# TensorE warm-up matmuls and placement of the RMS row copy in the value projection's prologue

A Trainium2 kernel in Tile, reviewed for correctness before it was run.

## The reference

~~~python
import jax, jax.numpy as jnp
from jax import lax
import numpy as np
D_MODEL = 1024
BATCH = 1
SEQ = 128
DEPTH = 2
DEC_BATCH = 1
DEC_SEQ = 256
PAST_LEN = 128
GRID_W = 64
N_MIXERS = 2
N_ATTN_LAYERS = (DEPTH + 1) // 2
N_GMLP_LAYERS = DEPTH // 2
N_HEADS = 16
HEAD_DIM = D_MODEL // N_HEADS
NA_ROWS = 8
NA_COLS = 16
Q_BLOCK = 128
CHUNK = 128
GMLP_WIDTH = 2 * D_MODEL
GMLP_GROUPS = 16
GMLP_GROUP_DIM = GMLP_WIDTH // GMLP_GROUPS
FFN_DIM = 2816
CONV_W = 3
EPS = 1e-6
kernel_name = 'hybrid_natten_gmlp_diffusion_step'
def rmsnorm(x, g):
    xf = x.astype(jnp.float32)
    y = xf * lax.rsqrt(jnp.mean(xf * xf, axis=-1, keepdims=True) + EPS)
    return (y * g.astype(jnp.float32)).astype(x.dtype)
def layernorm(x, g):
    xf = x.astype(jnp.float32)
    xc = xf - jnp.mean(xf, axis=-1, keepdims=True)
    y = xc * lax.rsqrt(jnp.mean(xc * xc, axis=-1, keepdims=True) + EPS)
    return (y * g.astype(jnp.float32)).astype(x.dtype)
def adaln(cond, w_ada, b_ada):
    mod = jax.nn.silu(cond) @ w_ada + b_ada
    return jnp.split(mod[:, None, :], 6, axis=-1)
def modulate(h, shift, scale):
    return h * (1 + scale) + shift
def qkv_proj(h, w_qkv):
    B, T, _ = h.shape
    qkv = (h @ w_qkv).reshape(B, T, 3, N_HEADS, HEAD_DIM)
    qkv = jnp.transpose(qkv, (2, 0, 3, 1, 4))
    return qkv[0], qkv[1], qkv[2]
def merge_heads(o):
    B, H, T, Dh = o.shape
    return jnp.transpose(o, (0, 2, 1, 3)).reshape(B, T, H * Dh)
def context_attention(q, k, v):
    B, H, S, Dh = q.shape
    nb = S // Q_BLOCK
    scale = HEAD_DIM ** -0.5
    qb = jnp.moveaxis(q.reshape(B, H, nb, Q_BLOCK, Dh), 2, 0)
    def block(qi):
        s = jnp.einsum('bhqd,bhkd->bhqk', qi, k).astype(jnp.float32) * scale
        p = jax.nn.softmax(s, axis=-1).astype(v.dtype)
        return jnp.einsum('bhqk,bhkd->bhqd', p, v)
    o = lax.map(block, qb)
    return jnp.moveaxis(o, 0, 2).reshape(B, H, S, Dh)
def neighbourhood_attention(q, k, v, k_ctx, v_ctx, rpb):
    B, H, T, Dh = q.shape
    rows = T // GRID_W
    kh = min(NA_ROWS, rows)
    n_win = kh * NA_COLS
    scale = HEAD_DIM ** -0.5
    qg = q.reshape(B, H, rows, GRID_W, Dh)
    kg = k.reshape(B, H, rows, GRID_W, Dh)
    vg = v.reshape(B, H, rows, GRID_W, Dh)
    r_idx = jnp.arange(rows)
    row_start = jnp.clip(r_idx - kh // 2, 0, rows - kh)
    cols = jnp.arange(GRID_W)
    col_start = jnp.clip(cols - NA_COLS // 2, 0, GRID_W - NA_COLS)
    col_idx = col_start[:, None] + jnp.arange(NA_COLS)[None, :]
    col_off = col_idx - cols[:, None] + (NA_COLS - 1)
    def row_block(args):
        q_r, r, rs = args
        k_blk = lax.dynamic_slice_in_dim(kg, rs, kh, axis=2)
        v_blk = lax.dynamic_slice_in_dim(vg, rs, kh, axis=2)
        k_win = k_blk[:, :, :, col_idx, :]
        v_win = v_blk[:, :, :, col_idx, :]
        row_off = rs + jnp.arange(kh) - r + (NA_ROWS - 1)
        bias = jnp.transpose(rpb[:, row_off][:, :, col_off], (0, 2, 1, 3))
        s_win = (jnp.einsum('bhqd,bhiqjd->bhqij', q_r, k_win).astype(jnp.float32) * scale
                 + bias.astype(jnp.float32)).reshape(B, H, GRID_W, n_win)
        s_ctx = jnp.einsum('bhqd,bhcd->bhqc', q_r, k_ctx).astype(jnp.float32) * scale
        p = jax.nn.softmax(jnp.concatenate([s_win, s_ctx], axis=-1), axis=-1).astype(v.dtype)
        p_win = p[..., :n_win].reshape(B, H, GRID_W, kh, NA_COLS)
        p_ctx = p[..., n_win:]
        return (jnp.einsum('bhqij,bhiqjd->bhqd', p_win, v_win)
                + jnp.einsum('bhqc,bhcd->bhqd', p_ctx, v_ctx))
    o = lax.map(row_block, (jnp.moveaxis(qg, 2, 0), r_idx, row_start))
    return jnp.moveaxis(o, 0, 2).reshape(B, H, T, Dh)
def chunk_gmlp(h, w_in, g_v, w_s, b_s, w_out):
    B, T, _ = h.shape
    nc = T // CHUNK
    z = jax.nn.gelu(h @ w_in)
    u, vv = jnp.split(z, 2, axis=-1)
    vv = layernorm(vv, g_v).reshape(B, nc, CHUNK, GMLP_GROUPS, GMLP_GROUP_DIM)
    mixed = jnp.einsum('gpq,bnqgc->bnpgc', w_s, vv) + jnp.transpose(b_s)[:, :, None]
    return (u * mixed.reshape(B, T, GMLP_WIDTH)) @ w_out
def conv_ffn(h, w_up, w_conv, b_conv, w_down):
    T = h.shape[1]
    a = h @ w_up
    pad = CONV_W // 2
    ap = jnp.pad(a, ((0, 0), (pad, pad), (0, 0)))
    a = sum(ap[:, j:j + T] * w_conv[j] for j in range(CONV_W)) + b_conv
    g, val = jnp.split(a, 2, axis=-1)
    return (jax.nn.silu(g) * val) @ w_down
def setup_inputs(seed: int = 0) -> dict:
    key = jax.random.key(seed)
    ks = jax.random.split(key, 24)
    D, E, F, G = D_MODEL, GMLP_WIDTH, FFN_DIM, GMLP_GROUPS
    nrm = jax.random.normal
    return {
        'x_prompt': nrm(ks[0], (BATCH, SEQ, D), jnp.float32),
        'x_sample': nrm(ks[1], (DEC_BATCH, DEC_SEQ, D), jnp.float32),
        'cache_k': nrm(ks[2], (DEC_BATCH, N_ATTN_LAYERS, N_HEADS, PAST_LEN, HEAD_DIM), jnp.float32),
        'cache_v': nrm(ks[3], (DEC_BATCH, N_ATTN_LAYERS, N_HEADS, PAST_LEN, HEAD_DIM), jnp.float32),
        'c': nrm(ks[4], (DEC_BATCH, D), jnp.float32),
        'c_ctx': nrm(ks[5], (D,), jnp.float32),
        'w_ada': nrm(ks[6], (DEPTH, D, 6 * D), jnp.float32) * D ** -0.5,
        'b_ada': nrm(ks[7], (DEPTH, 6 * D), jnp.float32) * 0.01,
        'norm_mix_g': 1.0 + 0.02 * nrm(ks[8], (DEPTH, D), jnp.float32),
        'norm_ffn_g': 1.0 + 0.02 * nrm(ks[9], (DEPTH, D), jnp.float32),
        'norm_final_g': 1.0 + 0.02 * nrm(ks[10], (D,), jnp.float32),
        'w_qkv': nrm(ks[11], (N_ATTN_LAYERS, D, 3 * D), jnp.float32) * D ** -0.5,
        'w_attn_out': nrm(ks[12], (N_ATTN_LAYERS, D, D), jnp.float32) * D ** -0.5,
        'rpb': 0.2 * nrm(ks[13], (N_ATTN_LAYERS, N_HEADS, 2 * NA_ROWS - 1, 2 * NA_COLS - 1), jnp.float32),
        'w_gmlp_in': nrm(ks[14], (N_GMLP_LAYERS, D, 2 * E), jnp.float32) * D ** -0.5,
        'g_gmlp_v': 1.0 + 0.02 * nrm(ks[15], (N_GMLP_LAYERS, E), jnp.float32),
        'w_spatial': nrm(ks[16], (N_GMLP_LAYERS, G, CHUNK, CHUNK), jnp.float32) * CHUNK ** -0.5,
        'b_spatial': 1.0 + 0.01 * nrm(ks[17], (N_GMLP_LAYERS, G, CHUNK), jnp.float32),
        'w_gmlp_out': nrm(ks[18], (N_GMLP_LAYERS, E, D), jnp.float32) * E ** -0.5,
        'w_ffn_up': nrm(ks[19], (DEPTH, D, 2 * F), jnp.float32) * D ** -0.5,
        'w_ffn_conv': nrm(ks[20], (DEPTH, CONV_W, 2 * F), jnp.float32) * CONV_W ** -0.5,
        'b_ffn_conv': 0.01 * nrm(ks[21], (DEPTH, 2 * F), jnp.float32),
        'w_ffn_down': nrm(ks[22], (DEPTH, F, D), jnp.float32) * F ** -0.5,
    }
def reference(x_prompt, x_sample, cache_k, cache_v, c, c_ctx, w_ada, b_ada, norm_mix_g,
              norm_ffn_g, norm_final_g, w_qkv, w_attn_out, rpb, w_gmlp_in, g_gmlp_v,
              w_spatial, b_spatial, w_gmlp_out, w_ffn_up, w_ffn_conv, b_ffn_conv, w_ffn_down):
    x = x_prompt
    ks_new, vs_new = [], []
    for l in range(DEPTH):
        sm, cm, gm, sf, cf, gf = adaln(c_ctx[None, :], w_ada[l], b_ada[l])
        h = modulate(rmsnorm(x, norm_mix_g[l]), sm, cm)
        j = l // N_MIXERS
        if l % N_MIXERS == 0:
            q, k, v = qkv_proj(h, w_qkv[j])
            mix = merge_heads(context_attention(q, k, v)) @ w_attn_out[j]
            ks_new.append(k)
            vs_new.append(v)
        else:
            mix = chunk_gmlp(h, w_gmlp_in[j], g_gmlp_v[j], w_spatial[j], b_spatial[j], w_gmlp_out[j])
        x = x + gm * mix
        h = modulate(rmsnorm(x, norm_ffn_g[l]), sf, cf)
        x = x + gf * conv_ffn(h, w_ffn_up[l], w_ffn_conv[l], b_ffn_conv[l], w_ffn_down[l])
    y_prompt = rmsnorm(x, norm_final_g)
    state_k = jnp.stack(ks_new, axis=1)
    state_v = jnp.stack(vs_new, axis=1)
    x = x_sample
    for l in range(DEPTH):
        sm, cm, gm, sf, cf, gf = adaln(c, w_ada[l], b_ada[l])
        h = modulate(rmsnorm(x, norm_mix_g[l]), sm, cm)
        j = l // N_MIXERS
        if l % N_MIXERS == 0:
            q, k, v = qkv_proj(h, w_qkv[j])
            o = neighbourhood_attention(q, k, v, cache_k[:, j], cache_v[:, j], rpb[j])
            mix = merge_heads(o) @ w_attn_out[j]
        else:
            mix = chunk_gmlp(h, w_gmlp_in[j], g_gmlp_v[j], w_spatial[j], b_spatial[j], w_gmlp_out[j])
        x = x + gm * mix
        h = modulate(rmsnorm(x, norm_ffn_g[l]), sf, cf)
        x = x + gf * conv_ffn(h, w_ffn_up[l], w_ffn_conv[l], b_ffn_conv[l], w_ffn_down[l])
    y_sample = rmsnorm(x, norm_final_g)
    return (y_prompt, y_sample, state_k, state_v)
_drawn_inputs = setup_inputs
def setup_inputs(seed=0):
    import zlib
    import numpy as np
    out = dict(_drawn_inputs(seed))
    spreads = {}
    factors = {'norm_mix_g': 3.261,
     'norm_ffn_g': 2.982,
     'norm_final_g': 24.02,
     'rpb': 22.872,
     'g_gmlp_v': 186.898,
     'b_spatial': 200.0,
     'b_ffn_conv': 7.213,
     'cache_k': 8.0,
     'cache_v': 8.0}
    for name, (base, spread) in spreads.items():
        noise = np.random.default_rng([zlib.crc32(name.encode()), seed]).standard_normal(out[name].shape)
        drawn = base * np.exp(spread * noise) if base else spread * noise
        out[name] = __import__('jax').numpy.asarray(drawn.astype(out[name].dtype))
    for name, factor in factors.items():
        out[name] = (out[name] * factor).astype(out[name].dtype)
    return out
~~~

## The kernel before

This version passed the check below.

~~~python
from contextlib import ExitStack
import concourse.bass as bass
import concourse.tile as tile
from concourse import mybir
from concourse.masks import make_identity
from concourse._compat import with_exitstack
F32 = mybir.dt.float32
F32R = mybir.dt.float32r
BF16 = mybir.dt.bfloat16
AF = mybir.ActivationFunctionType
ALU = mybir.AluOpType
AX = mybir.AxisListType
P = 128
D = 1024
KD = D // P
NPR = 128
NSA = 256
NT = NPR + NSA
GROUPS = ((0, 0, NPR), (1, NPR, NT))
HD = 64
NPAIR = 8
E2 = 2048
NG = 16
FF = 2816
KF = FF // P
EPS = 1e-6
NEG = -1e30
SM, CM, GM, SF, CF, GF = range(6)
O_MIXG, O_FFNG, O_FIN, O_GV, O_CW, O_CB = 0, 16, 32, 40, 56, 320
NPRM = 408
ADA_BUFS = 4
@with_exitstack
def backbone(ctx: ExitStack, tc: tile.TileContext, xT_in, cond_in, condr_in, b_ada_in, prm_in,
             ckT_in, cv_in, wsT_in, bs_in, rpb_in, w_ada, w_ada0, w_adaT, w_qk, w_v, w_o, w_gu, w_gv,
             w_gout, w_up, w_down, yT_out, skT_out, sv_out):
    nc = tc.nc
    PSUM = bass.MemoryType.PSUM
    cst = ctx.enter_context(tc.tile_pool(name="cst", bufs=1))
    stg = ctx.enter_context(tc.tile_pool(name="stg", bufs=3))
    whp = ctx.enter_context(tc.tile_pool(name="whp", bufs=5))
    wlp = ctx.enter_context(tc.tile_pool(name="wlp", bufs=5))
    adp = ctx.enter_context(tc.tile_pool(name="adp", bufs=ADA_BUFS))
    hp = ctx.enter_context(tc.tile_pool(name="hp", bufs=1))
    tmp = ctx.enter_context(tc.tile_pool(name="tmp", bufs=1))
    ps_mm = ctx.enter_context(tc.tile_pool(name="ps_mm", bufs=3, space=PSUM))
    ps_sc = ctx.enter_context(tc.tile_pool(name="ps_sc", bufs=2, space=PSUM))
    ps_ta = ctx.enter_context(tc.tile_pool(name="ps_ta", bufs=1, space=PSUM))
    ps_tb = ctx.enter_context(tc.tile_pool(name="ps_tb", bufs=1, space=PSUM))
    ps_ad = ctx.enter_context(tc.tile_pool(name="ps_ad", bufs=1, space=PSUM))
    def bank(pool):
        return pool.tile([P, 512], F32, name="bank", tag="bank")
    cond = cst.tile([P, KD, 2], F32, name="cond")
    nc.gpsimd.dma_start(cond, cond_in)
    xp = [cst.tile([P, 2, NT], F32, name=f"x{k}") for k in range(0, KD, 2)]
    x = [xp[k // 2][:, k % 2, :] for k in range(KD)]
    for k in range(KD // 2):
        nc.sync.dma_start(xp[k], xT_in[:, 2 * k:2 * k + 2, :])
    zero = cst.tile([P, 1], F32, name="zero")
    nc.vector.memset(zero, 0.0)
    nc.scalar.activation(zero, zero, AF.Silu)
    cond_s = cst.tile([P, KD, 32], F32, name="cond_s")
    nc.vector.memset(cond_s, 0.0)
    nc.scalar.activation(cond_s[:, :, 0:2], cond, AF.Silu)
    ident = cst.tile([P, P], F32, name="ident")
    make_identity(nc, ident)
    ones = cst.tile([P, P], F32, name="ones")
    nc.vector.memset(ones, 1.0)
    warm = bank(ps_ad)
    for _ in range(18):
        nc.tensor.matmul(warm[:, :P], ones, ones, start=True, stop=True)
    mhalf = cst.tile([P, 4], F32, name="mhalf")
    nc.vector.memset(mhalf, -0.5)
    def col(o):
        return prm[:, o:o + 1]
    def load(src, ahead=0):
        a, b = src.shape[1], src.shape[2]
        n = a * b
        st = stg.tile([P, 1024], F32, name="st", tag="st")
        hi = whp.tile([P, 1024], F32R, name="hi", tag="hi")
        nc.sync.dma_start(st[:, :n].rearrange("p (a b) -> p a b", b=b), src)
        lo = wlp.tile([P, 1024], F32R, name="lo", tag="lo")
        with tc.high_priority(ahead):
            nc.scalar.copy(hi[:, :n], st[:, :n])
            nc.vector.tensor_tensor(lo[:, :n], st[:, :n], hi[:, :n].bitcast(F32), ALU.subtract)
        return (hi[:, :n].rearrange("p (a b) -> p a b", b=b),
                lo[:, :n].rearrange("p (a b) -> p a b", b=b))
    def mac(out, a, b, start, stop):
        nc.tensor.matmul(out, a[0], b[0], start=start, stop=False)
        nc.tensor.matmul(out, a[0], b[1], start=False, stop=False)
        nc.tensor.matmul(out, a[1], b[0], start=False, stop=stop)
    def split(hi, lo, src):
        nc.scalar.copy(hi, src)
        nc.vector.tensor_tensor(lo, src, hi.bitcast(F32), ALU.subtract)
    mods = [cst.tile([P, 6, KD, 2], F32, name=f"mod{l}") for l in range(2)]
    def gain(l, pc, ks):
        g = (O_MIXG if pc == CM else O_FFNG) + 8 * l
        n = ks.stop - ks.start
        nc.vector.scalar_tensor_tensor(
            mods[l][:, pc, ks], mods[l][:, pc, ks], 1.0,
            prm[:, g + ks.start:g + ks.stop].unsqueeze(2).to_broadcast([P, n, 2]),
            ALU.add, ALU.mult)
    def ada_load(f, pool):
        w = []
        for hf in range(2):
            st = pool.tile([P, D], F32, name="adw", tag="adw")
            w.append(st.rearrange("p (a b) -> p a b", b=256))
            nc.sync.dma_start(w[hf], w_ada0[f, hf])
        return w
    w_first = ada_load(0, adp)
    b_ada = cst.tile([P, 2, 48], F32, name="b_ada")
    nc.sync.dma_start(b_ada, b_ada_in)
    prm = cst.tile([P, NPRM], F32, name="prm")
    nc.sync.dma_start(prm, prm_in)
    def ada_block(f, w, tpool=ps_tb):
        pa = bank(ps_ad)
        for kk in range(4):
            for hf in range(2):
                for q in range(2):
                    j = 2 * hf + q
                    tc.keep_in_program_order(
                        nc.tensor.matmul(pa[32 * j:32 * j + 32, 0:P], cond_s[:, 4 * hf + kk, :],
                                         w[hf][:, kk, P * q:P * q + P], start=(kk == 0),
                                         stop=(kk == 3), tile_position=(0, 32 * j)))
        sb = tmp.tile([P, 256], F32, name="ada_sb", tag="ada_sb")
        nc.scalar.copy(sb[:, :P], pa[:, :P])
        tp = bank(tpool)
        nc.tensor.transpose(tp[:, :P], sb[:, :P], ident)
        t = tp[:, :P].rearrange("p (h q r) -> p h q r", h=2, r=32)
        m = mods[0][:, 0:2, f]
        nc.vector.tensor_tensor(m, t[:, 0, :, 0:2],
                                b_ada[:, 0, 0:16].rearrange("p (q k) -> p q k", q=2)[:, :, f]
                                .unsqueeze(2).to_broadcast([P, 2, 2]), ALU.add)
        nc.vector.tensor_tensor(m, m, t[:, 1, :, 0:2], ALU.add)
        gain(0, CM, slice(f, f + 1))
    class Ada:
        def __init__(self):
            order = [(0, GM), (0, SF), (0, CF)]
            self.todo = [(l, pc, k) for l, pc in order for k in range(KD)]
            self.ready = []
            self.pa = self.done = None
        def load(self, n):
            for _ in range(n):
                if len(self.ready) == ADA_BUFS:
                    return
                l, pc, k = self.todo.pop(0)
                t = adp.tile([P, D], F32, name="adw", tag="adw")
                nc.sync.dma_start(t, w_ada[k * P:(k + 1) * P, (pc - GM) * D:(pc - GM + 1) * D])
                self.ready.append((l, pc, k, t))
        def run(self, n):
            for _ in range(n):
                if not self.ready:
                    self.load(1)
                self.one(*self.ready.pop(0))
        def one(self, l, pc, k, t):
            self.flush()
            if k == 0:
                self.pa = bank(ps_ad)
            for j in range(4):
                nc.tensor.matmul(self.pa[32 * j:32 * j + 32, 0:256], cond_s[:, k, :],
                                 t[:, 256 * j:256 * j + 256], start=(k == 0),
                                 stop=(k == KD - 1), tile_position=(0, 32 * j))
            if k == KD - 1:
                sb = tmp.tile([P, 256], F32, name="ada_sb", tag="ada_sb")
                nc.scalar.copy(sb, self.pa[:, 0:256])
                self.done = (l, pc, sb)
        def flush(self):
            if self.done is None:
                return
            l, pc, sb = self.done
            self.done = None
            tp = bank(ps_tb)
            for b in range(2):
                nc.tensor.transpose(tp[:, b * P:(b + 1) * P], sb[:, b * P:(b + 1) * P], ident)
            m = mods[l][:, pc]
            nc.vector.tensor_tensor(
                m.rearrange("p (j b) c -> p j b c", b=2),
                tp[:, 0:256].rearrange("p (b j r) -> p j b r", b=2, r=32)[:, :, :, 0:2],
                b_ada[:, l, pc * 8:pc * 8 + 8].rearrange("p (j b) -> p j b", b=2)
                .unsqueeze(3).to_broadcast([P, 4, 2, 2]), ALU.add)
            if pc == CF:
                gain(l, pc, slice(0, KD))
    ada = Ada()
    class AdaV:
        def __init__(self):
            self.cs = self.junk = None
            def both(l, p, q):
                return [(l, pc, k) for k in range(KD) for pc in (p, q)]
            def one(l, p):
                return [(l, p, k) for k in range(KD)]
            self.todo = (both(1, SM, CM)[:8]
                         + [t for k in range(KD) for t in ((0, GF, k), both(1, SM, CM)[8 + k])]
                         + one(1, GM) + both(1, SF, CF) + one(1, GF))
        def start(self, pool):
            self.cs = [pool.tile([P, D], F32, name=f"cs{c}") for c in range(2)]
            self.junk = pool.tile([P, D], BF16, name="junk")
            for c in range(2):
                nc.sync.dma_start(self.cs[c], condr_in[c:c + 1, :].partition_broadcast(P))
                nc.scalar.activation(self.cs[c], self.cs[c], AF.Silu)
        def run(self, n):
            for _ in range(n):
                l, pc, k = self.todo.pop(0)
                t = adp.tile([P, D], F32, name="adw", tag="adw")
                nc.sync.dma_start(t, w_adaT[l, pc, k])
                m = mods[l][:, pc, k]
                for c in range(2):
                    tc.keep_in_program_order(nc.vector.tensor_tensor_reduce(
                        self.junk, t, self.cs[c], 1.0, 0.0, ALU.mult, ALU.add, m[:, c:c + 1]))
                nc.vector.tensor_scalar(m, m, b_ada[:, l, pc * 8 + k:pc * 8 + k + 1], None, ALU.add)
                if pc in (CM, CF):
                    gain(l, pc, slice(k, k + 1))
    ada_v = AdaV()
    def mod(l, pc, k, c):
        return mods[l][:, pc, k, c:c + 1]
    sq = {}
    def square(k, tag="t384"):
        if k == 0:
            sq["acc"] = tmp.tile([P, NT], F32, name="sqacc", tag="sqacc")
            nc.scalar.activation(sq["acc"], x[k], AF.Square)
            return
        t = tmp.tile([P, NT], F32, name="t384", tag=tag, bufs=2 if tag == "t384" else 1)
        nc.scalar.activation(t, x[k], AF.Square)
        if k < KD - 1:
            nc.vector.tensor_tensor(sq["acc"], sq["acc"], t, ALU.add)
        else:
            sq["last"] = t
    def sums(pin=False):
        ss = bank(ps_tb)
        for i, src in enumerate((sq["acc"], sq["last"])):
            for b in range(3):
                mm = nc.tensor.matmul(ss[:, 2 * b:2 * b + 2], src[:, b * P:(b + 1) * P], ones[:, 0:2],
                                 start=(i == 0 and b == 0), stop=(i == 1 and b == 2))
                if pin:
                    tc.keep_in_program_order(mm)
        return ss
    def rms(ss=None, pin=False):
        if ss is None:
            ss = sums()
        v = tmp.tile([P, 4], F32, name="rv", tag="rv", bufs=2)
        r = rsqrt(ss[:, 0:6].rearrange("p (b c) -> p b c", c=2)[:, :, 0], v[:, 0:3], 1.0 / D)
        R = bank(ps_tb)
        for b in range(3):
            mm = nc.tensor.matmul(R[:, b * P:(b + 1) * P], r[:, b:b + 1].to_broadcast([P, P]), ident,
                                  start=True, stop=True)
            if pin and b == 0:
                tc.keep_in_program_order(mm)
        return R
    def rsqrt(src, v, scale):
        n = v.shape[1]
        nc.vector.tensor_scalar(v, src, scale, EPS, ALU.mult, ALU.add)
        y = tmp.tile([P, 4], F32, name="ry", tag="ry", bufs=2)[:, :n]
        nc.gpsimd.tensor_tensor(y, v, mhalf[:, :n], ALU.pow)
        t = tmp.tile([P, 4], F32, name="rt", tag="rt", bufs=2)[:, :n]
        nc.vector.tensor_tensor(t, y, y, ALU.mult)
        nc.vector.scalar_tensor_tensor(t, t, -0.5, v, ALU.mult, ALU.mult)
        r = tmp.tile([P, 4], F32, name="rr", tag="rr", bufs=2)[:, :n]
        nc.vector.scalar_tensor_tensor(r, t, 1.5, y, ALU.add, ALU.mult)
        return r
    hhi = hp.tile([P, KD, NT + 2], F32R, name="hhi")
    hlo = hp.tile([P, KD, NT + 2], F32R, name="hlo")
    def modulated(l, shift, scale, k, R):
        u = tmp.tile([P, NT], F32, name="t384", tag="t384", bufs=2)
        for c, a, b in GROUPS:
            nc.vector.scalar_tensor_tensor(u[:, a:b], x[k][:, a:b], mod(l, scale, k, c),
                                           R[:, a:b], ALU.mult, ALU.mult)
            nc.scalar.activation(hhi[:, k, a:b], u[:, a:b], AF.Identity,
                                 bias=mod(l, shift, k, c))
            nc.vector.scalar_tensor_tensor(hlo[:, k, a:b], u[:, a:b], mod(l, shift, k, c),
                                           hhi[:, k, a:b].bitcast(F32),
                                           ALU.add, ALU.subtract)
    def early(nxt, k):
        l, shift, scale = nxt
        split(hhi[:, k, NT:], hlo[:, k, NT:], mods[l][:, shift, k])
        for c, a, b in GROUPS:
            g = mod(l, scale, k, c)
            nc.scalar.activation(hhi[:, k, a:b], x[k][:, a:b], AF.Copy, scale=g)
            nc.vector.scalar_tensor_tensor(hlo[:, k, a:b], x[k][:, a:b], g,
                                           hhi[:, k, a:b].bitcast(F32), ALU.mult, ALU.subtract)
    def norm_first(nxt, units):
        w = [load(u) for u in units]
        Rp = rms()
        R = tmp.tile([P, NT], F32, name="R0", tag="R0")
        nc.scalar.copy(R, Rp[:, :NT])
        ps = [bank(q) for q in (ps_mm, ps_mm, ps_sc, ps_ta)[:len(w)]]
        for k in range(KD):
            for wi, p in zip(w, ps):
                mac(p[:, :NT + 2], wsel(wi, k, slice(0, P)), h(k, slice(0, NT + 2)),
                    k == 0, k == KD - 1)
        for k in range(KD):
            modulated(*nxt, k, R)
        return ps, R
    def late(ps, R, wkp):
        t = wkp.tile([P, NT], F32, name="lt", tag="lt")
        c = wkp.tile([P, 2], F32, name="lc", tag="lc")
        nc.vector.tensor_tensor(t, ps[:, :NT], R, ALU.mult)
        nc.vector.tensor_copy(c, ps[:, NT:NT + 2])
        return t, c
    def h(k, s=slice(0, NT)):
        return hhi[:, k, s], hlo[:, k, s]
    def residual(l, gate, m, ps, nxt=None):
        for c, a, b in GROUPS:
            nc.vector.scalar_tensor_tensor(x[m][:, a:b], ps[:, a:b], mod(l, gate, m, c),
                                           x[m][:, a:b], ALU.mult, ALU.add)
        square(m)
        if nxt is not None:
            early(nxt, m)
        if l == 1 and gate == GF:
            nc.scalar.activation(x[m], x[m], AF.Copy, scale=col(O_FIN + m))
    def wsel(w, k, s):
        return w[0][:, k, s], w[1][:, k, s]
    def project_values(V, vp):
        warm = bank(ps_ad)
        def keep_warm(src, n):
            for _ in range(n):
                tc.keep_in_program_order(
                    nc.tensor.matmul(warm[:, :P], src[:, :P], ones, start=True, stop=True))
        aw = {0: w_first}
        ws = {0: load(w_v[0])}
        for f in (1, 2):
            aw[f] = ada_load(f, vp)
        for k in range(KD):
            square(k, ("t384", "t384", "R0")[k % 3])
        ss = sums(True)
        keep_warm(sq["last"], 5)
        ada_block(0, aw.pop(0), ps_ta)
        Rp = rms(ss, True)
        R = tmp.tile([P, NT], F32, name="R0", tag="R0")
        nc.scalar.copy(R, Rp[:, :NT])
        acc = [bank(q) for q in (ps_mm, ps_mm, ps_mm, ps_sc, ps_sc, ps_ta)]
        for k in range(KD):
            modulated(0, SM, CM, k, R if k else Rp)
            if k + 1 < KD:
                ws[k + 1] = load(w_v[k + 1])
            if k + 3 < KD:
                aw[k + 3] = ada_load(k + 3, vp)
            w = ws.pop(k)
            for part, (ih, iw) in enumerate(((0, 0), (1, 0), (0, 1))):
                for half in range(2):
                    for b in range(3):
                        tc.keep_in_program_order(nc.tensor.matmul(
                            acc[3 * half + b], h(k, slice(b * P, (b + 1) * P))[ih],
                            w[iw][:, half, :], start=(k == 0 and part == 0),
                            stop=(k == KD - 1 and part == 2)))
            for f in (k + 2,) if k else (1, 2):
                if f in aw:
                    ada_block(f, aw.pop(f))
        for b in range(3):
            for half in range(2):
                nc.scalar.copy(V[:, b, 512 * half:512 * half + 512], acc[3 * half + b])
        nc.gpsimd.dma_start(sv_out, V[:, 0, :])
    def attention(V, pool, wkp):
        mask = pool.tile([P, 64], F32, name="mask")
        nc.gpsimd.memset(mask, 0.0)
        for rr in range(2):
            mk = mask[64 * rr:64 * rr + 64]
            nc.gpsimd.affine_select(out=mk[:, 0:48], in_=mk[:, 0:48], pattern=[[1, 48]],
                                    compare_op=ALU.is_ge, fill=NEG, base=8,
                                    channel_multiplier=-1)
            nc.gpsimd.affine_select(out=mk[:, 16:64], in_=mk[:, 16:64], pattern=[[-1, 48]],
                                    compare_op=ALU.is_ge, fill=NEG, base=7 - 16,
                                    channel_multiplier=1)
        cv = pool.tile([P, D], F32, name="cv")
        ohi = [pool.tile([P, NT], F32R, name=f"ohi{t}") for t in range(NPAIR)]
        olo = [pool.tile([P, NT], F32R, name=f"olo{t}") for t in range(NPAIR)]
        nc.sync.dma_start(cv, cv_in)
        allm = slice(0, P)
        HS = (slice(0, HD), slice(HD, P))
        def keys(t):
            kT = wkp.tile([P, 512], F32, name="kT", tag="kT", bufs=2)
            nc.sync.dma_start(kT[:, NT:512], ckT_in[:, t, :])
            w = load(w_qk[1, t])
            pk = bank(ps_mm)
            for k in range(KD):
                mac(pk[:, :NT], wsel(w, k, allm), h(k), k == 0, k == KD - 1)
            nc.scalar.copy(kT[:, 0:NT], pk[:, :NT])
            nc.gpsimd.dma_start(skT_out[:, t, :], kT[:, 0:NPR])
            ks = [wkp.tile([P, 512], F32R, name="ks", tag=f"ks{hh}", bufs=2) for hh in range(2)]
            for hh in range(2):
                a, b = HS[hh], HS[1 - hh]
                nc.scalar.copy(ks[hh][a], kT[a])
                nc.vector.tensor_tensor(ks[hh][b], kT[a], ks[hh][a].bitcast(F32), ALU.subtract)
            return ks
        def queries(t):
            w = load(w_qk[0, t])
            pq = bank(ps_mm)
            for k in range(KD):
                mac(pq[:, :NT], wsel(w, k, allm), h(k), k == 0, k == KD - 1)
            qd = [wkp.tile([P, NT], F32R, name="qd", tag=f"qd{hh}", bufs=2) for hh in range(2)]
            ql = wkp.tile([P, NT], F32R, name="ql", tag="ql", bufs=2)
            for hh in range(2):
                a, b = HS[hh], HS[1 - hh]
                nc.scalar.activation(qd[hh][a], pq[a, :NT], AF.Copy, scale=HD ** -0.5)
                nc.scalar.activation(qd[hh][b], pq[a, :NT], AF.Copy, scale=HD ** -0.5)
                nc.vector.scalar_tensor_tensor(ql[a], pq[a, :NT], HD ** -0.5,
                                               qd[hh][a].bitcast(F32), ALU.mult, ALU.subtract)
            return qd, ql
        def score(out, hh, q, ks, qs, cs):
            qd, ql = q
            a = HS[hh]
            nc.tensor.matmul(out, qd[hh][:, qs], ks[hh][:, cs], start=True, stop=False)
            nc.tensor.matmul(out, ql[a, qs], ks[hh][a, cs], start=False, stop=True)
        def bias(t):
            btr = wkp.tile([P, 2, 6, 64], F32, name="btr", tag="btr", bufs=1)
            for rr in range(2):
                for hh in range(2):
                    nc.sync.dma_start(
                        btr[64 * rr:64 * rr + 64, hh],
                        bass.AP(rpb_in.tensor,
                                rpb_in.offset + (2 * t + hh) * 465 + (5 - rr) * 31 - 48,
                                [[1, 64], [31, 6], [1, 64]]))
            bt = wkp.tile([P, 2, 6, 64], F32, name="bt", tag="bt", bufs=2)
            nc.vector.tensor_tensor(bt.rearrange("p h s c -> p (h s) c"),
                                    btr.rearrange("p h s c -> p (h s) c")[:, :, ::-1],
                                    mask.unsqueeze(1).to_broadcast([P, 12, 64]), ALU.add)
            return bt
        def softmax(dst, s, nm, st):
            sm, rs = st[:, 2:3], st[:, 3:4]
            nc.scalar.activation(dst, s, AF.Exp, bias=nm, accum_out=sm)
            nc.vector.reciprocal(rs, sm)
            nc.vector.tensor_scalar(dst, dst, rs, None, ALU.mult)
        def scores(t, hh, q, ks, bt):
            pr = wkp.tile([P, 2, NT], F32, name="pr", tag="pr", bufs=4)
            pc = wkp.tile([P, NPR], F32, name="pc", tag="pc", bufs=4)
            st = wkp.tile([P, 3, 4], F32, name="st", tag="st", bufs=4)
            for b in range(2):
                sc = bank(ps_sc)
                score(sc[:, :NT], hh, q, ks, slice(NPR + b * P, NPR + b * P + P),
                      slice(NPR, 512))
                if b == 0:
                    score(sc[:, NT:512], hh, q, ks, slice(0, NPR), slice(0, NPR))
                m1, nm = st[:, b, 0:1], st[:, b, 1:2]
                nc.vector.tensor_tensor_reduce(
                    sc[:, 0:NSA], sc[:, 0:NSA],
                    bt[:, hh, 2 - 2 * b:6 - 2 * b, :].rearrange("p s c -> p (s c)"),
                    1.0, -3e38, ALU.add, ALU.max, m1)
                nc.vector.tensor_reduce(nm, sc[:, NSA:NT], AX.X, ALU.max, negate=True)
                nc.vector.scalar_tensor_tensor(nm, m1, -1.0, nm, ALU.mult, ALU.min)
                softmax(pr[:, b, :], sc[:, :NT], nm, st[:, b])
                if b == 0:
                    nm = st[:, 2, 1:2]
                    nc.vector.tensor_reduce(nm, sc[:, NT:512], AX.X, ALU.max, negate=True)
                    softmax(pc, sc[:, NT:512], nm, st[:, 2])
            return pr, pc
        def values(t, ps):
            pv = bank(ps_mm)
            for hh in range(2):
                pr, pc = ps[hh]
                hs = slice(64 * hh, 64 * hh + 64)
                pT = wkp.tile([P, 896], F32, name="pT", tag="pT", bufs=2)
                ta = bank(ps_ta)
                for kb in range(2):
                    for b in range(2):
                        o = kb * 256 + b * P
                        nc.tensor.transpose(ta[:, o:o + P], pr[:, b, kb * P:kb * P + P], ident)
                nc.scalar.copy(pT[:, 0:512], ta)
                tb = bank(ps_tb)
                for b in range(2):
                    nc.tensor.transpose(tb[:, b * P:b * P + P], pr[:, b, 256:384], ident)
                nc.tensor.transpose(tb[:, 256:384], pc, ident)
                nc.scalar.copy(pT[:, 512:896], tb[:, :384])
                vs = slice(P * t + 64 * hh, P * t + 64 * hh + 64)
                nc.tensor.matmul(pv[hs, 0:NPR], V[:, 0, vs], pT[:, 768:896], start=True, stop=True,
                                 tile_position=(0, 64 * hh))
                for i, vv in enumerate((V[:, 1, vs], V[:, 2, vs], cv[:, vs])):
                    nc.tensor.matmul(pv[hs, NPR:NT], vv, pT[:, 256 * i:256 * i + 256],
                                     start=(i == 0), stop=(i == 2), tile_position=(0, 64 * hh))
            split(ohi[t], olo[t], pv[:, :NT])
        kT, qT, bt = keys(0), queries(0), bias(0)
        old = None
        for t in range(NPAIR):
            new = [scores(t, 0, qT, kT, bt)]
            if t < NPAIR - 1:
                kT2 = keys(t + 1)
                bt2 = bias(t + 1)
            new.append(scores(t, 1, qT, kT, bt))
            if t < NPAIR - 1:
                qT, kT, bt = queries(t + 1), kT2, bt2
            if old is not None:
                values(t - 1, old)
            old = new
            ada.load(3)
            ada.run(3)
        ada.flush()
        head = []
        for m in range(KD):
            w = load(w_o[m])
            po = bank(ps_mm if m != 2 else ps_sc)
            n = KD - 1 if m < 3 else KD
            for k in range(n):
                mac(po[:, :NT], wsel(w, k, allm), (ohi[k], olo[k]), k == 0, k == KD - 1)
            if m < 3:
                head.append((w, po))
            else:
                residual(0, GM, m, po, (0, SF, CF))
            if m == 1:
                values(NPAIR - 1, old)
            if m == 2:
                for i, (w, po) in enumerate(head):
                    mac(po[:, :NT], wsel(w, KD - 1, allm), (ohi[-1], olo[-1]), False, True)
                    residual(0, GM, i, po, (0, SF, CF))
    def conv(l, i, ps, wkp, tag):
        t = wkp.tile([P, NT], F32, name=tag, tag=tag)
        cw = [col(O_CW + (l * 3 + j) * 44 + i) for j in range(3)]
        nc.scalar.activation(t, ps[:, :NT], AF.Identity, bias=col(O_CB + l * 44 + i), scale=cw[1])
        for _, a, b in GROUPS:
            nc.vector.scalar_tensor_tensor(t[:, a + 1:b], ps[:, a:b - 1], cw[0], t[:, a + 1:b],
                                           ALU.mult, ALU.add)
            nc.vector.scalar_tensor_tensor(t[:, a:b - 1], ps[:, a + 1:b], cw[2], t[:, a:b - 1],
                                           ALU.mult, ALU.add)
        return t
    def ffn(l, pool, wkp, fill):
        ahi = [pool.tile([P, NT], F32R, name=f"ahi{i}") for i in range(KF)]
        alo = [pool.tile([P, NT], F32R, name=f"alo{i}") for i in range(KF)]
        allm = slice(0, P)
        def gate(i, pg, pv):
            g = conv(l, i, pg, wkp, "cg")
            v = conv(l, KF + i, pv, wkp, "cv")
            nc.scalar.activation(g, g, AF.Silu)
            nc.vector.tensor_tensor(g, g, v, ALU.mult)
            nc.scalar.copy(ahi[i], g)
            nc.vector.tensor_tensor(alo[i], g, ahi[i].bitcast(F32), ALU.subtract)
        order = [j for i in range(KF) for j in (i, KF + i)]
        ps, R = norm_first((l, SF, CF), [w_up[l, j] for j in order[:4]])
        def joined(p):
            t, c = late(p, R, wkp)
            for i, a, b in GROUPS:
                nc.scalar.activation(t[:, a:b], t[:, a:b], AF.Identity, bias=c[:, i:i + 1])
            return t
        for i in range(2):
            gate(i, joined(ps[2 * i]), joined(ps[2 * i + 1]))
        for n, j in enumerate(order[4:], 4):
            i = n // 2
            w = load(w_up[l, j], 50)
            ps.append(bank(ps_mm if i % 2 == 0 else ps_sc))
            for k in range(KD):
                mac(ps[n][:, :NT], wsel(w, k, allm), h(k), k == 0, k == KD - 1)
            if n % 2:
                gate(i, ps[n - 1], ps[n])
                if fill and 5 <= i < 21 and i % 2:
                    ada_v.run(1)
        for m in range(KD):
            ada_v.run(2 if fill else 1)
            ps = bank(ps_mm if m % 2 else ps_sc)
            for k0, kn in ((0, 8), (8, 8), (16, 6)):
                w = load(w_down[l, m, :, k0:k0 + kn, :])
                for kk in range(kn):
                    k = k0 + kk
                    mac(ps[:, :NT], wsel(w, kk, allm), (ahi[k], alo[k]), k == 0, k == KF - 1)
            residual(l, GF, m, ps, (1, SM, CM) if l == 0 else None)
    def gmlp(pool, wkp):
        vn = [pool.tile([P, 3, 512], F32, name="vn", tag="q", bufs=5) for _ in range(4)]
        bst = pool.tile([P, 3, 4, 6], F32, name="bst")
        mv = pool.tile([P, 3, 2], F32, name="mv")
        mhi = [pool.tile([P, NT], F32R, name=f"mhi{g}") for g in range(NG)]
        mlo = []
        ps, R = norm_first((1, SM, CM), [w_gu[g] for g in range(4)])
        us = []
        for g in range(4):
            t, c = late(ps[g], R, wkp)
            u = pool.tile([P, NT], F32, name=f"u{g}")
            for i, a, b in GROUPS:
                nc.scalar.activation(u[:, a:b], t[:, a:b], AF.Gelu_apprx_tanh, bias=c[:, i:i + 1])
            us.append(u)
        for q in range(4):
            acc = [bank(ps_mm) for _ in range(3)]
            for s in range(4):
                w = load(w_gv[q, s])
                for kk in range(2):
                    k = 2 * s + kk
                    for b in range(3):
                        mac(acc[b], h(k, slice(b * P, (b + 1) * P)), wsel(w, kk, slice(0, 512)),
                            k == 0, k == KD - 1)
            ada_v.run(3)
            for b in range(3):
                d = vn[q][:, b, :]
                nc.scalar.activation(d, acc[b], AF.Gelu_apprx_tanh)
                nc.vector.bn_stats(bst[:, b, q, :], d)
        for b in range(3):
            nc.vector.bn_aggr(mv[:, b, :], bst[:, b])
        rstd = rsqrt(mv[:, :, 1], tmp.tile([P, 4], F32, name="rv", tag="rv", bufs=2)[:, 0:3], 1.0)
        for q in range(4):
            for b in range(3):
                d = vn[q][:, b, :]
                nc.vector.tensor_scalar(d, d, mv[:, b, 0:1], rstd[:, b:b + 1],
                                        ALU.subtract, ALU.mult)
        allm = slice(0, P)
        for g in range(NG):
            if g % 2 == 0:
                ws = wkp.tile([P, 2, P], F32, name="ws", tag="ws")
                nc.sync.dma_start(ws, wsT_in[:, g:g + 2, :])
                bs = wkp.tile([P, 2, P], F32, name="bs", tag="bs")
                nc.sync.dma_start(bs, bs_in[g:g + 2, :].partition_broadcast(P))
            if g < 4:
                u = us[g]
            else:
                w = load(w_gu[g])
                pu = bank(ps_mm)
                for k in range(KD):
                    mac(pu[:, :NT], wsel(w, k, allm), h(k), k == 0, k == KD - 1)
                u = wkp.tile([P, NT], F32, name="u", tag="u", bufs=1)
                nc.scalar.activation(u, pu[:, :NT], AF.Gelu_apprx_tanh)
            pm = bank(ps_sc)
            for b in range(3):
                nc.tensor.matmul(pm[:, b * P:b * P + P], vn[g // 4][:, b, (g % 4) * P:(g % 4) * P + P],
                                 ws[:, g % 2, :], start=True, stop=True)
            m = wkp.tile([P, 3, P], F32, name="m", tag="m")
            nc.vector.scalar_tensor_tensor(
                m, pm[:, :NT].rearrange("p (b c) -> p b c", c=P), col(O_GV + g),
                bs[:, g % 2, :].unsqueeze(1).to_broadcast([P, 3, P]), ALU.mult, ALU.add)
            m2 = m.rearrange("p b c -> p (b c)")
            nc.vector.tensor_tensor(m2, m2, u, ALU.mult)
            if g % 4 == 0:
                lo4 = pool.tile([P, 4, NT], F32R, name="mlo", tag="q", bufs=5)
            mlo.append(lo4[:, g % 4, :])
            split(mhi[g], mlo[g], m2)
            if g > 3 and g % 2:
                ada_v.run(1)
        for m in range(KD):
            if m < 6:
                ada_v.run(1)
            ps = bank(ps_mm if m % 2 else ps_sc)
            for k0 in (0, 8):
                w = load(w_gout[m, :, k0:k0 + 8, :])
                for kk in range(KD):
                    k = k0 + kk
                    mac(ps[:, :NT], wsel(w, kk, allm), (mhi[k], mlo[k]), k == 0, k == NG - 1)
            residual(1, GM, m, ps, (1, SF, CF))
    with tc.tile_pool(name="v", bufs=1) as vpool:
        V = vpool.tile([P, 3, D], F32, name="V")
        with tc.tile_pool(name="vw", bufs=6) as wkp:
            project_values(V, wkp)
        with tc.tile_pool(name="att", bufs=1) as pool, tc.tile_pool(name="attw", bufs=2) as wkp:
            attention(V, pool, wkp)
    csp = ctx.enter_context(tc.tile_pool(name="cs", bufs=1))
    ada_v.start(csp)
    with tc.tile_pool(name="ffn0", bufs=1) as pool, tc.tile_pool(name="ffn0w", bufs=2) as wkp:
        ffn(0, pool, wkp, True)
    with tc.tile_pool(name="gm", bufs=1) as pool, tc.tile_pool(name="gmw", bufs=2) as wkp:
        gmlp(pool, wkp)
    with tc.tile_pool(name="ffn1", bufs=1) as pool, tc.tile_pool(name="ffn1w", bufs=2) as wkp:
        ffn(1, pool, wkp, False)
    R = rms()
    for k in range(KD):
        nc.vector.tensor_tensor(x[k], x[k], R[:, :NT], ALU.mult)
        (nc.sync, nc.scalar)[k % 2].dma_start(yT_out[:, k, :], x[k])
def _layout(inp):
    import numpy as np
    A = {n: np.asarray(a) for n, a in inp.items()}
    def feat(a):
        a = a.reshape(a.shape[:-1] + (a.shape[-1] // P, P))
        return np.moveaxis(a, -1, 0)
    xx = np.concatenate([A["x_prompt"][0], A["x_sample"][0]], axis=0)
    xT = xx.T.reshape(KD, P, NT).transpose(1, 0, 2)
    cond = feat(np.stack([A["c_ctx"], A["c"][0]])).transpose(0, 2, 1)
    prm = np.concatenate([
        feat(A["norm_mix_g"]).reshape(P, -1), feat(A["norm_ffn_g"]).reshape(P, -1),
        feat(A["norm_final_g"]), feat(A["g_gmlp_v"][0]),
        feat(A["w_ffn_conv"]).reshape(P, -1), feat(A["b_ffn_conv"]).reshape(P, -1)], axis=1)
    ckT = A["cache_k"][0, 0].reshape(NPAIR, 2, P, HD).transpose(1, 3, 0, 2).reshape(P, NPAIR, P)
    cv = A["cache_v"][0, 0].transpose(1, 0, 2).reshape(P, D)
    wsT = A["w_spatial"][0].transpose(2, 0, 1)
    def units(w):
        k, m = w.shape
        return w.reshape(k // P, P, m // P, P).transpose(2, 1, 0, 3)
    w_qkv, w_gin, w_ada = A["w_qkv"][0], A["w_gmlp_in"][0], A["w_ada"]
    w_ada0 = w_ada[0, :, :2 * D].reshape(2, 4, P, 2, KD, P).transpose(4, 0, 2, 1, 3, 5)
    w_adaT = w_ada.reshape(2, D, 6, KD, P).transpose(0, 2, 3, 4, 1)
    return {
        "xT": xT, "cond": cond, "condr": np.stack([A["c_ctx"], A["c"][0]]),
        "b_ada": feat(A["b_ada"]), "prm": prm, "ckT": ckT, "cv": cv,
        "wsT": wsT, "bs": A["b_spatial"][0], "rpb": A["rpb"][0, :, :, ::-1], "w_ada": w_ada[0, :, 2 * D:5 * D],
        "w_ada0": w_ada0.reshape(KD, 2, P, 4, 256), "w_adaT": w_adaT,
        "w_qk": units(w_qkv[:, :2 * D]).reshape(2, NPAIR, P, KD, P),
        "w_v": w_qkv[:, 2 * D:].reshape(KD, P, 2, 512),
        "w_o": units(A["w_attn_out"][0]),
        "w_gu": units(w_gin[:, :E2]),
        "w_gv": w_gin[:, E2:].reshape(4, 2, P, 4, 512).transpose(3, 0, 2, 1, 4),
        "w_gout": units(A["w_gmlp_out"][0]),
        "w_up": np.stack([units(w) for w in A["w_ffn_up"]]),
        "w_down": np.stack([units(w) for w in A["w_ffn_down"]]),
    }
_OUTS = (("yT", (P, KD, NT)), ("skT", (P, NPAIR, NPR)), ("sv", (P, D)))
def kernel(**inputs):
    import numpy as np
    import concourse.bacc as bacc
    from concourse.bass_utils import run_bass_kernel_spmd
    nc = bacc.Bacc("TRN2", target_bir_lowering=False, num_devices=1)
    arrays, args = {}, []
    for name, a in _layout(inputs).items():
        a = np.ascontiguousarray(a)
        arrays[f"in_{name}"] = a
        args.append(nc.dram_tensor(f"in_{name}", a.shape, mybir.dt.from_np(a.dtype),
                                   kind="ExternalInput").ap())
    for name, shape in _OUTS:
        args.append(nc.dram_tensor(f"out_{name}", shape, F32, kind="ExternalOutput").ap())
    with tile.TileContext(nc) as tc:
        backbone(tc, *args)
    r = run_bass_kernel_spmd(nc, [arrays], core_ids=[0]).results[0]
    yT = r["out_yT"].transpose(1, 0, 2).reshape(D, NT)
    y = yT.T
    sk = r["out_skT"].reshape(2, HD, NPAIR, NPR).transpose(2, 0, 3, 1).reshape(1, 1, 16, NPR, HD)
    sv = r["out_sv"].reshape(NPR, 16, HD).transpose(1, 0, 2).reshape(1, 1, 16, NPR, HD)
    return (np.ascontiguousarray(y[:NPR])[None], np.ascontiguousarray(y[NPR:])[None],
            np.ascontiguousarray(sk), np.ascontiguousarray(sv))
~~~

## The change

The change shortens the prologue of `project_values`, between the RMS statistics and the first value-projection matmuls. Six more throwaway matmuls follow `rms(ss, True)`, so that TensorE stays busy and its clock stays up while VectorE and ScalarE build the first modulated slice. The copy of the broadcast row from PSUM into `R` moves behind `modulated` for `k == 0`. That call already reads `Rp` directly, so the copy leaves ScalarE's critical path; slices 1 to 7 read `R` as before.

~~~diff
--- before.py
+++ after.py
@@ -322,13 +322,15 @@
         ss = sums(True)
         keep_warm(sq["last"], 5)
         ada_block(0, aw.pop(0), ps_ta)
         Rp = rms(ss, True)
+        keep_warm(ones, 6)
         R = tmp.tile([P, NT], F32, name="R0", tag="R0")
-        nc.scalar.copy(R, Rp[:, :NT])
         acc = [bank(q) for q in (ps_mm, ps_mm, ps_mm, ps_sc, ps_sc, ps_ta)]
         for k in range(KD):
             modulated(0, SM, CM, k, R if k else Rp)
+            if k == 0:
+                nc.scalar.copy(R, Rp[:, :NT])
             if k + 1 < KD:
                 ws[k + 1] = load(w_v[k + 1])
             if k + 3 < KD:
                 aw[k + 3] = ada_load(k + 3, vp)
~~~

## The check

The check is the build for the chip, then a run in the instruction-level simulator with its race detector on. The run must end, and the outputs must be finite and agree with the reference within bounds. The ways it can end:

A. it passes
B. a data race: two accesses to the same memory (SBUF, PSUM or DRAM) that nothing orders, a PSUM bank conflict among them
C. a semaphore race: a wait that different increments can meet, or an increment or clear that is not ordered with a wait and can change what the wait sees
D. deadlock or hang: instructions wait on each other for ever, whether the build finds the cycle, the simulator stops, or the run times out
E. NaN or inf turns up in an output or on the way
F. wrong values: finite, but they differ from the reference by more than the check allows
G. a read of memory that was never written or still holds another tile's data, or an access out of bounds
H. the build refuses the kernel: no space, an operand or instruction that the hardware rules do not allow, or a check of the builder such as low-precision accumulation
I. the chip stops the program with an error

## The review, before the run

**Warm bank in `ps_ad` (least trust).** The pool is declared with `bufs=1`, and every `bank(...)` tile shares the tag "bank". All users of `ps_ad` therefore rotate through one slot. The five PSUM pools take 3+2+1+1+1 = 8 banks, which is all of PSUM (the Trainium skill, "PSUM — Partial Sum Buffer"), so there is no spare.

`project_values` creates `warm = bank(ps_ad)` once, and the closure `keep_warm` always writes that tile. The PE order in the code is:

1. `sums(True)`: six pinned matmuls into `ps_tb`.
2. `keep_warm(sq["last"], 5)`: five pinned matmuls. The first of them gives `warm` the only slot.
3. `ada_block(0, aw.pop(0), ps_ta)`: `pa = bank(ps_ad)`, then 4·2·2 = 16 matmuls, each under `tc.keep_in_program_order`. The first needs the `ps_ad` slot, so `warm` must be released.
4. `rms(ss, True)`: its `b == 0` matmul is pinned.
5. New: `keep_warm(ones, 6)`, six pinned matmuls into the same `warm`.

A tile is released only after all its accessors. Before the change `warm` had five accessors, all ahead of `pa`, so the slot came free. Now it has eleven, and six stand behind `pa`:

- The first `pa` matmul waits for the release of `warm`.
- The release of `warm` waits for the six matmuls of step 5.
- Those six are pinned on TensorE behind the sixteen `pa` matmuls and the pinned `R` matmul.

That is a closed cycle. Without the pins the scheduler could hoist the six dummies ahead of `pa`, since they depend only on `ones` and on `warm`'s earlier writes. `keep_warm` wraps each one in `tc.keep_in_program_order`, and `rms(ss, True)` does the same for its first `R` matmul, behind the transpose of `sb`, so that way out is shut. No second slot exists either. The top-level `warm` does not help, because it is a different tile, finished after its 18 matmuls. Slot allocation happens at build time, so the cycle should be reported there, before any simulation. A fresh `bank(ps_ad)` for the second burst would avoid it: its first write would wait only for the `sb` copy out of `pa`.

**Moved copy of `Rp`.** `modulated(0, SM, CM, 0, Rp)` reads `Rp` in PSUM, and the copy now reads it afterwards. The next taker of `ps_tb` is the transpose of `ada_block(1)`, at the end of trip 0. Both reads are traced before that, so the release of `Rp` covers them. `ada_block(0)` uses `ps_ta` for its transpose and does not disturb `ps_tb`. Safe.

**`R` tile.** Tag "R0" has one slot, used earlier by `square` at k = 2 and 5. Those tiles are consumed by the adds into `sqacc` before `R` is written. `sq["last"]` is k = 7, tag "t384", so it is not in this slot. `R` is first written in trip 0 and first read in trip 1. Safe.

**Accumulators.** `acc` takes 3 + 2 + 1 banks from `ps_mm`, `ps_sc` and `ps_ta`. The `ps_ta` bank follows the transpose of `ada_block(0)`, which is read by two VectorE adds before release. This is unchanged and acyclic by itself.

**Later `ps_ad` users.** The `pa` tiles of blocks 1 to 7 are each read into `ada_sb` before the next. None is written again after a successor starts.

**Operands and numerics.** `ones` is a [128, 128] F32 tile set by `memset`; output `warm[:, :P]` is 512 bytes per partition, inside one bank, with `start=True, stop=True`. Nothing reads `warm`. The value copied into `R` is the same as before. No new uninitialised read, dtype problem or value error appears.

**Races and semaphores.** No manual semaphore exists. Access tracking orders all touched tiles, so a PSUM conflict would need the build to get past the slot cycle first.

The remaining doubt is whether pinning binds across `pa` and `warm`. If it were only a preference, the dummies could move ahead and the kernel would pass.

Chances: A 5%, B 1%, C 0%, D 90%, E 0%, F 1%, G 1%, H 2%, I 0%.

Forecast: D.

## The result

The version deadlocked.

~~~text
DeadlockException: Deadlock detected!
Tile bank_203 (needed by I-204, InstMatmult from kernel.py::121) is waiting for a slot of tag 'bank' (without tag= or offset=, a tile's tag is its name) of pool 'ps_ad' (bufs=1); all of that tag's slots are held by bank_154.
Tile adw_350 (needed by I-351, InstDMACopy from kernel.py::107) is waiting for a slot of tag 'adw' (without tag= or offset=, a tile's tag is its name) of pool 'vw' (bufs=6); all of that tag's slots are held by adw_161, adw_163, adw_165, adw_167, adw_267, adw_269.
Tile hi_522 (needed by I-525, InstTensorCopy from kernel.py::83) is waiting for a slot of tag 'hi' (without tag= or offset=, a tile's tag is its name) of pool 'whp' (bufs=5); all of that tag's slots are held by hi_156, hi_262, hi_345, hi_404, hi_463.
Tile st_732 (needed by I-734, InstDMACopy from kernel.py::80) is waiting for a slot of tag 'st' (without tag= or offset=, a tile's tag is its name) of pool 'stg' (bufs=3); all of that tag's slots are held by st_521, st_580, st_635.
Tile btr_886 (needed by I-887, InstDMACopy from kernel.py::407) is waiting for a slot of tag 'btr' (without tag= or offset=, a tile's tag is its name) of pool 'attw' (bufs=1); all of that tag's slots are held by btr_811.
Tile adw_964 (needed by I-965, InstDMACopy from kernel.py::147) is waiting for a slot of tag 'adw' (without tag= or offset=, a tile's tag is its name) of pool 'adp' (bufs=4); all of that tag's slots are held by adw_137, adw_139, adw_960, adw_962.
Tile kT_1006 (needed by I-1007, InstDMACopy from kernel.py::371) is waiting for a slot of tag 'kT' (without tag= or offset=, a tile's tag is its name) of pool 'attw' (bufs=2); all of that tag's slots are held by kT_730, kT_845.
If the tiles on a line above must be live at the same time, raise bufs= for their tag or give some of them another tag.
  line 697, in kernel: with tile.TileContext(nc) as tc:
~~~

## The repair

A later version passed the same check. Against the failing version:

~~~diff
--- before.py
+++ after.py
@@ -308,8 +308,8 @@
     def wsel(w, k, s):
         return w[0][:, k, s], w[1][:, k, s]
     def project_values(V, vp):
-        warm = bank(ps_ad)
         def keep_warm(src, n):
+            warm = bank(ps_ad)
             for _ in range(n):
                 tc.keep_in_program_order(
                     nc.tensor.matmul(warm[:, :P], src[:, :P], ones, start=True, stop=True))
~~~

## Why

The fault is one PSUM tile with accessors on both sides of another tile that needs the same slot. Three pieces of code make it:

- `ps_ad` is declared with `bufs=1`, and `bank` gives every tile the tag "bank".
- `warm = bank(ps_ad)` stands once, at the top of `project_values`, and the closure `keep_warm` writes that tile on every call.
- The change adds `keep_warm(ones, 6)` after `Rp = rms(ss, True)`.

**Code order.** The holder, `warm`, comes first: `keep_warm(sq["last"], 5)` writes it with five matmuls. The waiter comes second: `ada_block(0, aw.pop(0), ps_ta)` asks for `pa = bank(ps_ad)` and writes it with 4·2·2 = 16 matmuls. After the waiter come the holder's six new matmuls.

**Who waits for whom.** The first `pa` matmul waits for the slot that `warm` holds. `warm` is released only after its last accessor, which is now the sixth new matmul. That matmul is wrapped in `tc.keep_in_program_order`, and so is the first `R` matmul ahead of it, which stands behind the transpose of `sb`, the copy of `pa`, so TensorE must take it after the sixteen of `ada_block`. Neither side can move.

**The message agrees.** Its first tile entry has `bank_203` waiting for `ps_ad`, whose slot is held by `bank_154`. Counting lines from `kernel.py::107`, the DMA of `ada_load`, puts `kernel.py::121` on the matmul of `ada_block`. `bank_154` stands just before `hi_156`, the `hi` tile of `load(w_v[0])`, which is where `warm` is created. `adw_137` and `adw_139`, still held in `adp`, fit the two tiles of `w_first`, which only `ada_block(0)` reads.

**The other lines are the queue behind this.**

- `vw` has six slots. Blocks 1, 2 and 3 take two tiles each, so `adw_350` is the first tile of block 4, asked for in the trip with `k` = 1.
- `whp` has five slots. The `hi` tiles of `w_v[0]` to `w_v[4]` fill them, and `hi_522` is that of `w_v[5]`. The matmuls that would free the first stand behind `ada_block(0)` on TensorE.
- `st_732`, `btr_886`, `kT_1006` and `adw_964` belong to the attention code that follows.

Raising `bufs` for those tags, as the last advice in the message might suggest, would not touch the cycle.

**The repair** moves `warm = bank(ps_ad)` inside `keep_warm`, so each call takes a new tile. The first tile ends with its five matmuls. `pa` then takes the slot and ends with the copy into `sb`. The second warm tile waits for that copy, does its six matmuls, and leaves the slot for `ada_block(1)`. Each of these waits for the `ps_ad` slot now points backwards in code order. This cures the fault, and the added work stays: the diff leaves `keep_warm(ones, 6)` and the moved `nc.scalar.copy(R, Rp[:, :NT])` as they were, and that version passed. The moved copy is therefore not enough to deadlock the build, and it is no link of the cycle above.

**Not settled.** No run shows the failing version without the pins on `keep_warm`, so it is not shown that the pins are necessary to the cycle. A second slot for `ps_ad` was not run either; the five PSUM pools already take 3+2+1+1+1 = 8 banks. Whether the extra matmuls save any time is not shown.

## On a chip

No program comes out of the build, so this fault cannot reach a chip; that rests on the tool message. If the same order were placed by hand in one bank, by the code the six matmuls with `start=True` would overwrite `pa[:, :P]` and must come after the copy into `sb` (in code order the transpose of `sb`, which needs that copy, stands before them on TensorE), and the Trainium skill's page "PSUM — Partial Sum Buffer" says that a TensorE write and a ScalarE read of one bank and quadrant at once raise an error (not run).

## The review in hindsight

The review was right in letter and in cause. The deciding step was to list the TensorE order of the prologue and count the accessors of `warm` on each side of `pa`: "Now it has eleven, and six stand behind `pa`". With `bufs=1` and the pins on `keep_warm` and on the first `R` matmul, that closes the cycle.

It also checked the way out, that the dummies might be hoisted, and kept a small doubt there. The deadlock shows that they did not move ahead; whether they would have done so without the pins, no run shows. The remedy it named, "A fresh `bank(ps_ad)` for the second burst", is what the repair does. Its finding that the moved copy is safe is borne out by the version that passed with the copy unchanged. No real flaw is seen in the steps that led to the forecast.

## What to carry to other kernels

When a change adds one more use of a tile, find that tile's last accessor again and list every tile of the same pool and tag that is first written before it. With `bufs=1`, a use that program order keeps behind a successor's first write closes a cycle; here the build reported it. A helper that closes over one tile stretches its life to the last call; taking the tile inside the helper ends it with each call, which is open where nothing later needs the tile's contents. Start on the deadlock message with the line whose waiter lies earliest in the code and look for a cycle there, since the other lines may only be queued behind it.
